# A change to a kernel

A Trainium2 kernel in raw Bass. Each change is traced through the code before it is run; then its result is given, and at the end why.

## The inputs

From the reference program:

~~~python
D_MODEL = 1024
BATCH = 1
SEQ = 512
DEPTH = 1
N_Q_HEADS = 16
N_KV_HEADS = 4
HEAD_DIM = 64
WINDOW = 128
ATTN_BLOCK = WINDOW
SSD_EXPAND = 2
D_INNER = SSD_EXPAND * D_MODEL
SSD_HEAD_DIM = 64
N_SSD_HEADS = D_INNER // SSD_HEAD_DIM
N_SSD_GROUPS = 4
D_STATE = 128
SSD_CONV = 4
CHUNK = 128
D_FF = 2816
FFN_CONV = 3
EPS = 1e-5
NEG = -1e30
Q_DIM = N_Q_HEADS * HEAD_DIM
KV_DIM = N_KV_HEADS * HEAD_DIM
BC_DIM = N_SSD_GROUPS * D_STATE
XBC_DIM = D_INNER + 2 * BC_DIM
IN_SPLITS = (Q_DIM, KV_DIM, KV_DIM, D_INNER, XBC_DIM, N_SSD_HEADS, D_MODEL, D_MODEL)
IN_DIM = sum(IN_SPLITS)
kernel_name = "hybrid_swa_sink_ssd_convffn"
_drawn_inputs = setup_inputs
def setup_inputs(seed: int = 0) -> dict:
    key = jax.random.key(seed)
    ks = jax.random.split(key, 24)
    f32 = jnp.float32
    nrm = lambda k, shape, scale: jax.random.normal(k, shape, f32) * scale
    dt0 = jnp.exp(jax.random.uniform(ks[9], (DEPTH, N_SSD_HEADS), f32,
                                     jnp.log(0.001), jnp.log(0.1)))
    return {
        "x": nrm(ks[0], (BATCH, SEQ, D_MODEL), 1.0),
        "norm1_w": 1.0 + nrm(ks[1], (DEPTH, D_MODEL), 0.02),
        "w_in": nrm(ks[2], (DEPTH, D_MODEL, IN_DIM), D_MODEL ** -0.5),
        "b_gate": nrm(ks[3], (DEPTH, 2 * D_MODEL), 0.02),
        "attn_sinks": nrm(ks[4], (DEPTH, N_Q_HEADS), 0.5),
        "w_attn_o": nrm(ks[5], (DEPTH, Q_DIM, D_MODEL), Q_DIM ** -0.5),
        "ssd_conv_w": nrm(ks[6], (DEPTH, SSD_CONV, XBC_DIM), SSD_CONV ** -0.5),
        "ssd_conv_b": nrm(ks[7], (DEPTH, XBC_DIM), 0.02),
        "dt_bias": dt0 + jnp.log(-jnp.expm1(-dt0)),
        "a_log": jnp.log(jax.random.uniform(ks[10], (DEPTH, N_SSD_HEADS), f32, 1.0, 16.0)),
        "d_skip": 1.0 + nrm(ks[11], (DEPTH, N_SSD_HEADS), 0.02),
        "ssd_norm_w": 1.0 + nrm(ks[12], (DEPTH, D_INNER), 0.02),
        "w_ssd_o": nrm(ks[13], (DEPTH, D_INNER, D_MODEL), D_INNER ** -0.5),
        "w_out": nrm(ks[14], (DEPTH, D_MODEL, D_MODEL), D_MODEL ** -0.5),
        "norm2_w": 1.0 + nrm(ks[15], (DEPTH, D_MODEL), 0.02),
        "w_up": nrm(ks[16], (DEPTH, D_MODEL, 2 * D_FF), D_MODEL ** -0.5),
        "ffn_conv_w": nrm(ks[17], (DEPTH, FFN_CONV, 2 * D_FF), FFN_CONV ** -0.5),
        "ffn_conv_b": nrm(ks[18], (DEPTH, 2 * D_FF), 0.02),
        "w_down": nrm(ks[19], (DEPTH, D_FF, D_MODEL), D_FF ** -0.5),
        "final_norm_w": 1.0 + nrm(ks[20], (D_MODEL,), 0.02),
    }
def setup_inputs(seed=0):
    import zlib
    import numpy as np
    out = dict(_drawn_inputs(seed))
    spreads = {}
    factors = {'norm1_w': 3.161,
     'b_gate': 8.0,
     'attn_sinks': 28.496,
     'ssd_conv_b': 3.838,
     'd_skip': 62.704,
     'ssd_norm_w': 5.556,
     'norm2_w': 4.27,
     'ffn_conv_b': 4.311,
     'final_norm_w': 8.709}
    for name, (base, spread) in spreads.items():
        noise = np.random.default_rng([zlib.crc32(name.encode()), seed]).standard_normal(out[name].shape)
        drawn = base * np.exp(spread * noise) if base else spread * noise
        out[name] = __import__('jax').numpy.asarray(drawn.astype(out[name].dtype))
    for name, factor in factors.items():
        out[name] = (out[name] * factor).astype(out[name].dtype)
    return out
~~~

## The kernel

This version passes the check below. Parts that the changes do not touch are left out, as marked.

~~~python
import concourse.bass as bass
from concourse import mybir
from contextlib import ExitStack
F32 = mybir.dt.float32
F32R = mybir.dt.float32r
I32 = mybir.dt.int32
ALU = mybir.AluOpType
ACT = mybir.ActivationFunctionType
AX = mybir.AxisListType
P = 128
SEQ, D = 512, 1024
NT = SEQ // P
KT = D // P
HQ, HKV, HD = 16, 4, 64
GQ = HQ // HKV
DI = 2 * D
NH, NG, NS = 32, 4, 128
HG = NH // NG
TG = DI // NG // P
XBC = DI + 2 * NG * NS
FF = 2816
FT = FF // P
EPS = 1e-5
NEG = -1e30
# ... lines 25 to 33 left out
CH = 2048
VW = HKV * HD + NH
CHUNKS = [("vd", 0), ("vd", 1), ("k", 0)] + [("q", i) for i in range(4)]
# ... lines 37 to 43 left out
SO_BANK = (0, 2, 4, 0)
# ... lines 45 to 47 left out
AT = {ch: n for n, ch in enumerate(CHUNKS)}
UP0 = AT[("up", 0)]
UP_LOOP = (1, FT // 2 - 1)
def is_loop(kind, i):
    return kind == "up" and UP_LOOP[0] <= i // 2 < UP_LOOP[1]
def opens_loop(kind, i):
    return kind == "up" and i == 2 * UP_LOOP[0]
FORM_B = ("vd", "out", "down")
DONE = {}
# ... lines 57 to 60 left out
        DONE[_c, _p] = _n
    DONE[_c] = _n
VD_ORDER = ((0, 0), (0, 1), (0, 2), (1, 0), (1, 1), (1, 2), (0, 3), (1, 3))
for _k, _ct in enumerate(VD_ORDER):
    DONE[_ct] = _k + 1
DONE[0], DONE[1] = DONE[0, 3], DONE[1, 3]
# ... lines 67 to 70 left out
    DONE[_c2, _p], DONE[_c3, _p] = DONE[_c2 - 1] + 2 * _p + 1, DONE[_c2 - 1] + 2 * _p + 2
DONE[_c2] = DONE[_c2, 3]
N_ATT = NT * HKV
N_SSD = NG * NT
SLOTS = {"PE": 2, "ACT": 3, "DVE": 3, "POOL": 1}
ATT_STAGES = (
# ... lines 77 to 80 left out
SSD_STAGES = (
# ... lines 82 to 86 left out
RIDES = {}
def ride(engine, slot, what, n):
    RIDES.setdefault((engine, slot), []).append((n, what))
def first_unit(n):
    if n < N_SSD // 2:
        return 2 * AT[("ga", 0)] + 2.125 * n
    return 2 * AT[("xs", 6)] - 1 + 1.875 * (n - N_SSD // 2)
ATT_AT = (-4.5, -3.25, -2, -0.5, 1, 2.75, 4.5, 6.25, 8, 9.75, 11.5, 12.75, 14, 15.25, 16.5, 18)
# ... lines 95 to 118 left out
def rides_at(engine, c, u, slot=0):
    return sorted(RIDES.get((engine, SLOTS[engine] * (2 * c + u) + slot), []),
                  key=lambda r: r[0] if isinstance(r[0], int) else r[0][0] * NT + NT - 1.5)
def att_step(n):
    return 2 * (n // 8) + n % 2, (n % 8) // 2
def hybrid_layer(nc, x, norm1_w, w_in, b_gate, attn_sinks, w_attn_o, ssd_conv_w, ssd_conv_b, dt_bias,
# ... lines 125 to 127 left out
    with ctx:
        base = 16512
        def sb(name, shape, kb, dt=F32):
            return nc.alloc_sbuf_tensor_at(name, shape, dt, offset=base + int(kb * 1024))
# ... lines 132 to 134 left out
        whi = sb("w_hi", [P, 2, CH], 48, F32R)
        wlo = sb("w_lo", [P, 2, CH], 64, F32R)
# ... lines 137 to 148 left out
        xnat = sb("x_nat", [P, NT, D], 112)
        xsc = sb("x_scaled", [P, 2, D], 128)
        junk = sb("junk", [P, D], 136)
# ... lines 152 to 161 left out
        S = sb("scores", [P, 2, GQ, P], 128)
# ... lines 163 to 186 left out
        fnw = sb("final_norm_row", [P, D], 16)
        fo = sb("final_out", [P, NT, D], 80)
        fjunk = sb("f_junk", [P, 512], 28)
# ... lines 190 to 196 left out
        small = sb("small", [P, 512], 197)
# ... lines 198 to 207 left out
        PS = ctx.enter_context(nc.psum_tensor("banks", [P, 8, 512], F32))
        NX = XBC // P
        PARAM_SIZES = (5 * NX, 4 * FT + 32, 4 * FT)
        CW = lambda k, t: cwh[:, k * NX + t:k * NX + t + 1]
        CB = lambda t: cwh[:, 4 * NX + t:4 * NX + t + 1]
        bg0 = 4 * FT
        snw = pcol[:, 1, bg0 + 16:bg0 + 32]
        def FW(k, j, f):
            if j:
                return fwh[:, k, bass.ds(f, 1)]
            return pcol[:, 1 + k // 2, bass.ds((k % 2) * 2 * FT + f, 1)]
        ss, sd, rs = small[:, 0:8], small[:, 8:16], small[:, 16:24]
        mx, m_, nm, rsum, es, den, rden = [small[:, 104 + 8 * k:112 + 8 * k].rearrange("p (b j) -> p b j", b=2)
                                           for k in range(7)]
        snk = small[:, 52:68]
        epsc = small[:, 68:69]
        ddt = small[:, 320:320 + NT * NH].rearrange("p (t h) -> p t h", t=NT)
        fss, fsd, frs = small[:, 80:84], small[:, 84:88], small[:, 88:92]
        gsd, grs = small[:, 172:176], small[:, 176:180]
        fhs, fhb = small[:, 160:164], small[:, 164:168]
        acs = small[:, 192:192 + NT * NH]
        hss, hsd, hrs = small[:, 92:96], small[:, 96:100], small[:, 100:104]
        acs_d = nc.dram_tensor("acs_scratch", [NH, SEQ], F32, kind="Internal").ap()
        mixa_d = nc.dram_tensor("mixa_scratch", [KT, P, SEQ], F32, kind="Internal").ap()
        gs_d = nc.dram_tensor("gs_scratch", [KT, P, SEQ], F32, kind="Internal").ap()
        PARAM_ROWS = [
            (stage[0:96, 0, :], ssd_conv_w[0].rearrange("k (t p) -> (k t) p", p=P)),
            (stage[96:120, 0, :], ssd_conv_b[0].rearrange("(t p) -> t p", p=P)),
# ... lines 236 to 242 left out
            (dskb[:, :], d_skip[0].unsqueeze(0).broadcast_to([P, NH])),
            (snk, attn_sinks[0].unsqueeze(0).broadcast_to([P, HQ])),
        ]
        def sem(name):
            return ctx.enter_context(nc.semaphore(name))
        n1_in, n2_in, n1_spread = sem("norm1_in"), sem("norm2_in"), sem("norm1_spread")
        n1_copy, n1_pad = sem("norm1_copied"), sem("norm1_padded")
        x_in = [sem(f"x_in{t}") for t in range(NT)]
        params_in = sem("params_in")
        w_in_slot = [sem(f"w_loaded{i}") for i in range(2)]
        w_rounded, w_split = sem("w_rounded"), sem("w_split")
        consts = sem("consts")
        pcols_t, pcols = sem("param_transposed"), sem("params_ready")
        gemm_done = sem("gemm_done")
        n_sq, n_sd, n_rs, n_sc, n_tp, n_hi, n_lo = [sem("n_" + s) for s in (
            "squared", "root", "rstd", "scaled", "transposed", "hi", "lo")]
# ... lines 259 to 282 left out
        so_g, so_a, so_hi, so_lo = [sem("so_" + s) for s in ("gated", "added", "hi", "lo")]
        h_in = sem("h_x_in")
        h_add = sem("h_added")
        u_acc, u_tap, u_tanh, u_silu, u_mul, u_hi, u_lo = [sem("up_" + s) for s in (
            "bias", "tap", "tanh", "silu", "mul", "hi", "lo")]
        dn_add = sem("down_added")
        f_sq, f_sd, f_rs, f_pre, f_left, f_right, fnw_in = [sem("final_" + s) for s in (
            "squared", "root", "rstd", "left_weighted", "left_out", "right_out", "row_in")]
        f_st, f_bias = sem("final_stored"), sem("final_first_half")
        win = w_in[0]
        def down_tiles(i):
            sizes = (3, 3, 4, 4, 4, 4)
            kc = i % 6
            return sum(sizes[:kc]), sizes[kc]
        def chunk_dmas(c):
            kind, i = CHUNKS[c]
            slot = raw[:, c % 2, :]
            def cols(w, k0, nk, c0, nc_):
                return w[k0 * P:(k0 + nk) * P, c0:c0 + nc_].rearrange("(t p) n -> p t n", p=P)
            a = slot.rearrange("p (t n) -> p t n", t=KT)
# ... lines 303 to 339 left out
        def tiles_in(c):
            kind, i = CHUNKS[c]
            if kind == "vd":
                return 4, VW
            if kind == "down":
                return down_tiles(i)[1], 512
            return (4, 512) if kind == "out" else (KT, 256)
        def halves(c):
            n, w = tiles_in(c)
            return (0, (n // 2) * w), ((n // 2) * w, n * w)
# ... lines 350 to 355 left out
        def first_pair(it):
            return isinstance(it, int) and it == 0
        def tile_of(buf, f):
            return buf[:, f, :] if isinstance(f, int) else buf[:, bass.ds(f, 1), :].rearrange("p one l -> p (one l)")
        block = ctx.enter_context(nc.Block())
        @block.sync
        def _(eng):
            def load_up(it, j):
                c = UP0 + j
                slot = raw[:, c % 2, :].rearrange("p (t n) -> p t n", t=KT)
                eng.wait_ge(w_split, 4 * it + 2 * (c - 1))
                src = w_up[0][:, bass.ds(256 * it + j * FF, 256)].rearrange("(t p) n -> p t n", p=P)
                eng.dma_start(slot, src).then_inc(w_in_slot[c % 2], 16)
            for c in range(len(CHUNKS)):
                if opens_loop(*CHUNKS[c]):
                    with eng.Fori(*UP_LOOP) as it:
                        for j in range(2):
                            load_up(it, j)
                if is_loop(*CHUNKS[c]):
                    continue
                for t in ((0,), (1, 2, 3))[c] if c < 2 else ():
                    eng.dma_start(xnat[:, t, :], x[0, t * P:(t + 1) * P, :]).then_inc(x_in[t], 16)
                if c >= 2:
                    eng.wait_ge(w_split, 2 * (c - 1))
                for dst, src in chunk_dmas(c):
                    eng.dma_start(dst, src).then_inc(w_in_slot[c % 2], 16)
                if c == 1:
                    for dst, src in PARAM_ROWS:
                        eng.dma_start(dst, src).then_inc(params_in, 16)
                if c == AT[("so", (2, 1))]:
                    eng.wait_ge(gemm_done, DONE[AT[("gs", 3)]])
                    eng.dma_start(h[:, :, :], x[0].rearrange("(t p) n -> p t n", p=P)).then_inc(h_in, 16)
                if c == AT[("out", 3)]:
                    eng.wait_ge(gemm_done, DONE[AT[("so", (3, 1))]])
                    eng.dma_start(n2row[:, :], norm2_w[0].unsqueeze(0).broadcast_to([P, D])).then_inc(n2_in, 16)
                if c == AT[("down", 3)]:
                    eng.wait_ge(gemm_done, DONE[AT[("up", 21)]])
                    eng.dma_start(fnw[:, :], final_norm_w.unsqueeze(0).broadcast_to([P, D])).then_inc(fnw_in, 16)
            for t in range(NT):
                for nh in range(2) if t == NT - 1 else (slice(0, 2),):
                    if t < NT - 1 or nh == 0:
                        eng.wait_ge(f_left, t + 1)
                    if t < NT - 1 or nh == 1:
                        eng.wait_ge(f_right, t + 1)
                    cols = slice(0, D) if t < NT - 1 else slice(nh * 512, nh * 512 + 512)
                    eng.dma_start(out[0, t * P:(t + 1) * P, cols], fo[:, t, cols]).then_inc(f_st, 16)
            eng.wait_ge(f_st, 16 * (NT + 1))
        @block.gpsimd
        def _(eng):
            n = [0]
            def made(ins):
                n[0] += 1
                ins.then_inc(consts, 1)
# ... lines 409 to 473 left out
        def _(eng):
            A = nc.scalar
            def split(c, pairs=0):
                eng.wait_ge(w_in_slot[c % 2], 16 * pairs + loads_before[c])
                if c >= 4:
                    eng.wait_ge(gemm_done, 4 * pairs + DONE[c - 2])
                for lo_, hi_ in halves(c):
                    A.activation(whi[:, c % 2, lo_:hi_], raw[:, c % 2, lo_:hi_], ACT.Copy).then_inc(w_rounded, 1)
            def norm_square(t, k, src, scratch, total, root):
                if k:
                    eng.wait_ge(n_sq, k)
                A.activation(scratch, src[:, t, :], ACT.Square, accum_out=total[:, t:t + 1]).then_inc(n_sq, 1)
                eng.wait_ge(n_sq, k + 1)
                A.activation(root[:, t:t + 1], total[:, t:t + 1], ACT.Sqrt, bias=epsc, scale=1.0 / D).then_inc(n_sd, 1)
            def norm_round(t, k, hi):
                for hf in range(2):
                    eng.wait_ge(n_tp, 2 * k + hf + 1)
                    A.activation(hi[:, hf * KT // 2:(hf + 1) * KT // 2, t * P:(t + 1) * P],
                                 PS[:, 4 + 2 * (t % 2) + hf, :].rearrange("p (k l) -> p k l", l=P),
                                 ACT.Copy).then_inc(n_hi, 1)
            def rides(c, u, slot):
                for n, what in rides_at("ACT", c, u, slot):
# ... lines 496 to 575 left out
                    elif what == "squares":
                        g, cc = n // NT, n % NT
                        eng.wait_ge(d_y, n + 1)
                        A.activation(yo[:, :].rearrange("p (i l) -> p i l", i=TG),
                                     sz[:, TG * g:TG * g + TG, cc * P:(cc + 1) * P], ACT.Square).then_inc(d_sq, 1)
                    elif what == "group_norm":
                        gg, part = n
                        f = TG * gg + part - 1
                        if part == 0:
                            eng.wait_ge(d_sum, gg + 1)
                            if gg:
                                eng.wait_ge(g_w, TG * gg)
                            A.activation(gsd, PS[:, 7, 0:NT], ACT.Sqrt, bias=epsc, scale=1.0 / (TG * P)).then_inc(g_sd, 1)
                        elif part <= TG:
                            eng.wait_ge(g_w, f + 1)
                            A.activation(y_hi[:, f, :], sz[:, f, :], ACT.Copy).then_inc(g_hi, 1)
            def up_unit(it, j, u):
                b = 2 * j + u
                dst = (cacc, ga2)[j][:, u, :]
                eng.wait_ge(gemm_done, 4 * it + DONE[UP0 + j, u])
                if not first_pair(it):
                    eng.wait_ge(u_lo if j else u_mul, 2 * it + (u - 1))
                A.activation(dst, PS[:, b, :], ACT.Identity, bias=FW(3, j, 2 * it + u),
                             scale=FW(2, j, 2 * it + u)).then_inc(u_acc, 1)
                if j:
                    eng.wait_ge(u_tap, 8 * it + 2 * (2 * j + u) + 2)
                    A.activation(cth[:, u, :], ga2[:, u, :], ACT.Tanh).then_inc(u_tanh, 1)
                    eng.wait_ge(u_mul, 2 * it + u + 1)
                    A.activation(tile_of(act_hi, 2 * it + u), ga2[:, u, :], ACT.Copy).then_inc(u_hi, 1)
            eng.dma_start(n1row[N1P:N1P + 1, :], norm1_w[0].unsqueeze(0)).then_inc(n1_in, 16)
            eng.wait_ge(consts, 1)
            A.activation(small[:, 168:169], epsc, ACT.Sqrt).then_inc(n_tab, 1)
            def square_x(t):
                eng.wait_ge(x_in[t], 16)
                norm_square(t, t, xnat, junk[:, :], ss, sd)
            def round_x(t, hf):
                eng.wait_ge(n_tp, 2 * t + hf + 1)
                A.activation(xn_hi[:, hf * KT // 2:(hf + 1) * KT // 2, t * P:(t + 1) * P],
                             PS[:, 4 + 2 * (t % 2) + hf, :].rearrange("p (k l) -> p k l", l=P),
                             ACT.Copy).then_inc(n_hi, 1)
            def round_w(c, hf):
                if hf == 0:
                    eng.wait_ge(w_in_slot[c], loads_before[c])
                lo_, hi_ = halves(c)[hf]
                A.activation(vhi[:, c, lo_:hi_], raw[:, c, lo_:hi_], ACT.Copy).then_inc(w_rounded, 1)
            square_x(0)
            round_w(0, 0)
            round_w(0, 1)
            eng.wait_ge(n_sc, 1)
            A.activation(n1all[:, :], PS[:, 2, :], ACT.Copy).then_inc(n1_copy, 1)
            round_x(0, 0)
            square_x(1)
# ... lines 628 to 639 left out
            for c, (kind, i) in enumerate(CHUNKS):
# ... lines 641 to 650 left out
                for u in range(2):
                    rides(c, u, 0)
                    if kind in ("k", "q"):
                        eng.wait_ge(gemm_done, DONE[c, u])
                        if kind == "k":
                            A.activation(kT[:, u, :], PS[:, u, :], ACT.Copy).then_inc(qk_ready, 1)
                        else:
                            A.activation(qT[:, 2 * i + u, :], PS[:, u, :], ACT.Copy,
                                         scale=HD ** -0.5).then_inc(qk_ready, 1)
                    elif kind in ("bc", "xs"):
                        t = 2 * i + u + (16 if kind == "bc" else 0)
                        eng.wait_ge(gemm_done, DONE[c, u])
                        if k_conv == 0:
                            eng.wait_ge(pcols, 11)
# ... lines 665 to 681 left out
                    elif kind == "ga":
# ... lines 683 to 686 left out
                        A.activation(cth[:, u, :], PS[:, u, :], ACT.Tanh, scale=0.5,
                                     bias=bgh[:, 2 * i + u:2 * i + u + 1]).then_inc(g_tanh, 1)
                    elif kind == "gs":
                        eng.wait_ge(gemm_done, DONE[c, u])
                        eng.wait_ge(z_out, k_z)
                        if i:
                            eng.wait_ge(gs_sp[u], 16 * i)
                        A.activation(cth[:, u, :], PS[:, u, :], ACT.Tanh, scale=0.5,
                                     bias=bgh[:, 8 + 2 * i + u:8 + 2 * i + u + 1]).then_inc(gs_tanh, 1)
                    elif kind == "so" and i[1] == 1:
                        f = 2 * i[0] + u
                        eng.wait_ge(so_a, f + 1)
                        A.activation(mix_hi[:, f, :], cacc[:, u, :], ACT.Copy, scale=0.5).then_inc(so_hi, 1)
                    elif kind == "up":
                        up_unit(i // 2, i % 2, u)
                    if kind not in ("bc", "xs"):
                        rides(c, u, 1)
                    if kind == "vd" and i == 1 and u == 1:
                        eng.wait_ge(params_in, 16 * len(PARAM_ROWS))
                        A.activation(nA[:, :], nA[:, :], ACT.Exp).then_inc(spa, 1)
                        eng.wait_ge(spc, 1)
                        A.activation(sp[0][:, :], sp[0][:, :], ACT.Exp, scale=-1.0).then_inc(spa, 1)
                    rides(c, u, 2)
                if kind == "out" and i == 3:
# ... lines 711 to 720 left out
                if kind == "down" and i == 8:
                    for t in range(NT):
                        eng.wait_ge(dn_add, t + 1)
                        if t:
                            eng.wait_ge(f_sq, t)
                        A.activation(fjunk[:, :], h[:, t, 0:512], ACT.Square, accum_out=fhs[:, t:t + 1]).then_inc(f_sq, 1)
            for t in range(NT):
                eng.wait_ge(dn_add, NT + t + 1)
                if t == 0:
                    eng.wait_ge(f_bias, 1)
                eng.wait_ge(f_sq, NT + t)
                A.activation(fjunk[:, :], h[:, t, 512:D], ACT.Square, accum_out=fss[:, t:t + 1]).then_inc(f_sq, 1)
                eng.wait_ge(f_sq, NT + t + 1)
                A.activation(fsd[:, t:t + 1], fss[:, t:t + 1], ACT.Sqrt, bias=fhb[:, t:t + 1], scale=1.0 / D).then_inc(f_sd, 1)
                eng.wait_ge(f_rs, t + 1)
                eng.wait_ge(f_pre, t + 1)
                A.activation(fo[:, t, 0:512], fo[:, t, 0:512], ACT.Identity, scale=frs[:, t:t + 1]).then_inc(f_left, 1)
        @block.vector
        def _(eng):
            V = nc.vector
            def bcast(cols, n, width):
                return cols.unsqueeze(2).broadcast_to([P, n, width])
            def split(c, pairs=0):
                for k, (lo_, hi_) in enumerate(halves(c)):
                    eng.wait_ge(w_rounded, 4 * pairs + (2 * c + k + 1))
                    V.tensor_tensor(wlo[:, c % 2, lo_:hi_], raw[:, c % 2, lo_:hi_], f32(whi[:, c % 2, lo_:hi_]),
                                    ALU.subtract).then_inc(w_split, 1)
            def norm_scale(t, k, src, root, inv, dst, row):
                eng.wait_ge(n_sd, k + 1)
                V.reciprocal(inv[:, t:t + 1], root[:, t:t + 1]).then_inc(n_rs, 1)
                eng.wait_ge(n_rs, k + 1)
                if t == 0:
                    eng.wait_ge(n2_in, 16)
                eng.wait_ge(n_tp, 2 * (k - 1))
                V.scalar_tensor_tensor(out=dst[:, t % 2, :], in0=src[:, t, :], scalar=inv[:, t:t + 1], in1=row[:, :],
                                       op0=ALU.mult, op1=ALU.mult).then_inc(n_sc, 1)
            def norm_lo(t, k, hi, lo):
                for hf in range(2):
                    eng.wait_ge(n_hi, 2 * k + hf + 1)
                    part = (slice(0, P), slice(hf * KT // 2, (hf + 1) * KT // 2), slice(t * P, (t + 1) * P))
                    V.tensor_tensor(lo[part], PS[:, 4 + 2 * (t % 2) + hf, :].rearrange("p (k l) -> p k l", l=P),
                                    f32(hi[part]), ALU.subtract).then_inc(n_lo, 1)
            def final_right(t):
                eng.wait_ge(f_rs, t + 1)
                V.scalar_tensor_tensor(out=fo[:, t, 512:D], in0=h[:, t, 512:D], scalar=frs[:, t:t + 1],
                                       in1=fnw[:, 512:D], op0=ALU.mult, op1=ALU.mult).then_inc(f_right, 1)
            n_yo = n_yx = n_stm = 0
            def rides(c, u, slot):
                nonlocal n_yo, n_yx, n_stm
                for n, what in rides_at("DVE", c, u, slot):
                    if what == "group_norm":
                        gg, part = n
                        f = TG * gg + part - 1
                        if part == 0:
                            eng.wait_ge(g_sd, gg + 1)
                            if gg:
                                eng.wait_ge(g_bc, gg)
                            V.reciprocal(grs, gsd).then_inc(g_rs, 1)
                        else:
                            if part <= TG:
# ... lines 781 to 791 left out
                    if what == "cumulated_decay":
                        eng.wait_ge(acs_tp, 1)
                        V.tensor_scalar(nacs[:, :, :].rearrange("p t h -> p (t h)"), PS[:, 3, 0:NT * NH],
                                        -1.0, None, ALU.mult).then_inc(acs_nat, 1)
                        V.tensor_copy(acs, PS[:, 3, 0:NT * NH]).then_inc(acs_nat, 1)
                        V.tensor_copy(cdec[:, :, :].rearrange("p t h -> p (t h)"),
                                      PS[:, 3, NT * NH:2 * NT * NH]).then_inc(acs_nat, 1)
                        eng.wait_ge(acs_nat, 3)
                        V.tensor_tensor(ddt, cdec[:, :, :], nacs[:, :, :], ALU.add).then_inc(d_dd, 1)
                    elif what == "end_decays":
                        eng.wait_ge(d_de, 1)
# ... lines 803 to 929 left out
            def rest_of_x(t, hf):
                eng.wait_ge(n_hi, N1_AT[t, hf])
                part = (slice(0, P), slice(hf * KT // 2, (hf + 1) * KT // 2), slice(t * P, (t + 1) * P))
                V.tensor_tensor(xn_lo[part], PS[:, 4 + 2 * (t % 2) + hf, :].rearrange("p (k l) -> p k l", l=P),
                                f32(xn_hi[part]), ALU.subtract).then_inc(n_lo, 1)
            def rest_of_w(c, hf):
                lo_, hi_ = halves(c)[hf]
                eng.wait_ge(w_rounded, 2 * c + hf + 1)
                V.tensor_tensor(vlo[:, c, lo_:hi_], raw[:, c, lo_:hi_], f32(vhi[:, c, lo_:hi_]),
                                ALU.subtract).then_inc(w_split, 1)
# ... lines 940 to 963 left out
            for c, (kind, i) in enumerate(CHUNKS):
# ... lines 965 to 984 left out
                if kind == "vd" and i == 1:
# ... lines 986 to 988 left out
                    eng.wait_ge(pcols, 3)
                    V.tensor_scalar(cwh[:, 0:5 * NX], pcol[:, 0, 0:5 * NX], 0.5, None, ALU.mult).then_inc(pcols, 1)
                    V.tensor_scalar(bgh[:, :], pcol[:, 1, bg0:bg0 + 16], 0.5, None, ALU.mult).then_inc(pcols, 1)
                    for k in range(4):
                        o = (k % 2) * 2 * FT + FT
                        V.tensor_scalar(fwh[:, k, :], pcol[:, 1 + k // 2, o:o + FT], 0.5, None, ALU.mult).then_inc(pcols, 1)
                    for hh in range(2):
                        V.tensor_copy(dsk[hh * HD:(hh + 1) * HD, :], dskb[hh * HD:(hh + 1) * HD, hh:NH:2]).then_inc(pcols, 1)
                    X = dtr[:, :, :].rearrange("p t h -> p (t h)")
                    e, z, w, pl, r, q_ = (s_[:, :] for s_ in sp)
                    eng.wait_ge(v_ready, 2 * NT)
                    V.tensor_scalar(q_, X, -1.0, None, ALU.mult).then_inc(spd, 1)
                    eng.wait_ge(spd, 1)
                    V.tensor_tensor(e, X, q_, ALU.max).then_inc(spc, 1)
                if kind == "k":
                    eng.wait_ge(spa, 2)
                    def chained(ins):
                        nonlocal n_sp
                        n_sp += 1
                        ins.then_inc(spd, 1)
                        eng.wait_ge(spd, n_sp + 1)
# ... lines 1010 to 1023 left out
                if kind == "down" and i == 9:
                    eng.wait_ge(f_sq, NT)
                    V.tensor_scalar(fhb, fhs, 1.0 / D, EPS, ALU.mult, ALU.add).then_inc(f_bias, 1)
                    eng.wait_ge(fnw_in, 16)
                    for t in range(NT):
                        V.tensor_tensor(fo[:, t, 0:512], h[:, t, 0:512], fnw[:, 0:512], ALU.mult).then_inc(f_pre, 1)
                if kind in FORM_B and kind != "vd":
                    add, nh, last = (h_add, i // 2, i % 2 == 1) if kind == "out" else (dn_add, i // 6, i % 6 == 5)
                    if last:
                        for t in range(NT):
                            eng.wait_ge(gemm_done, DONE[c, t])
                            if kind == "out" and nh == 0 and t == 0:
                                eng.wait_ge(h_in, 16)
                            hv = h[:, t, nh * 512:nh * 512 + 512]
                            V.tensor_tensor(hv, hv, PS[:, (4, 0)[nh] + t, :], ALU.add).then_inc(add, 1)
                            if kind == "out" and nh == 1:
                                if t == NT - 1:
                                    norm_scale(t, NT + t, h, hsd, hrs, hsc, n2row)
                                    split(c + 2)
                                if t:
                                    norm_lo(t - 1, NT + t - 1, hn_hi, hn_lo)
# ... lines 1045 to 1048 left out
                            if kind == "down" and nh == 1:
                                if t:
                                    final_right(t - 1)
                                eng.wait_ge(f_sd, t + 1)
                                V.reciprocal(frs[:, t:t + 1], fsd[:, t:t + 1]).then_inc(f_rs, 1)
                        if kind == "out" and nh == 1:
                            norm_lo(NT - 1, 2 * NT - 1, hn_hi, hn_lo)
                    continue
                for u in range(2):
# ... lines 1058 to 1061 left out
                    if kind in ("bc", "xs"):
# ... lines 1063 to 1065 left out
                        for back in (1, 2, 3):
                            if back > 1:
                                eng.wait_ge(c_tap, 3 * k_conv + back - 1)
                            V.scalar_tensor_tensor(out=acc[:, back:SEQ], in0=b[:, 0:SEQ - back], scalar=CW(3 - back, t),
                                                   in1=acc[:, back:SEQ], op0=ALU.mult, op1=ALU.add).then_inc(c_tap, 1)
                        rides(c, u, 1)
                        eng.wait_ge(c_tanh, k_conv + 1)
                        dst = bc[:, t - 16, :] if kind == "bc" else xs[:, t, :]
                        V.scalar_tensor_tensor(out=dst, in0=cth[:, u, :], scalar=1.0, in1=acc,
                                               op0=ALU.add, op1=ALU.mult).then_inc(c_out, 1)
                        k_conv += 1
                    elif kind == "z":
# ... lines 1078 to 1080 left out
                        V.scalar_tensor_tensor(out=sz[:, 2 * i + u, :], in0=cth[:, u, :], scalar=1.0, in1=b,
                                               op0=ALU.add, op1=ALU.mult).then_inc(z_out, 1)
                        k_z += 1
                    elif kind == "ao":
                        eng.wait_ge(gemm_done, DONE[c, u])
                        eng.wait_ge(g_tanh, 2 * i + u + 1)
                        if i:
# ... lines 1088 to 1106 left out
        def _(eng):
            T = nc.tensor
            freed_by = {}
            def take(b, sem_, value):
                if b in freed_by:
                    eng.wait_ge(*freed_by[b])
                freed_by[b] = (sem_, value)
            def three(out_, w, m, first, last):
                T.matmul(out_, w[0], m[0], start=first, stop=False)
                T.matmul(out_, w[0], m[1], start=False, stop=False)
                return T.matmul(out_, w[1], m[0], start=False, stop=last)
            def norm_transposes(t, k, src):
                b = 4 + 2 * (t % 2)
                eng.wait_ge(n_sc, NT + k + 1)
                for hf in range(2):
                    take(b + hf, n_lo, 2 * k + hf + 1)
                    for j in range(4):
                        kt = 4 * hf + j
                        ins = T.transpose(PS[:, b + hf, j * P:(j + 1) * P], src[:, t % 2, kt * P:(kt + 1) * P], ident[:, :])
                    ins.then_inc(n_tp, 1)
# ... lines 1127 to 1248 left out
            def up_unit(it, j, u):
                c = UP0 + j
                eng.wait_ge(u_tap, 8 * it + 2 * (2 * j + u) - 6)
                for kt in range(KT):
                    if u == 0 and kt in (0, KT // 2):
                        eng.wait_ge(w_split, 4 * it + 2 * c + 1 + (kt > 0))
                    w_ = slice(kt * 256 + u * P, kt * 256 + (u + 1) * P)
                    ins = three(PS[:, 2 * j + u, :], (whi[:, c % 2, w_], wlo[:, c % 2, w_]),
                                (hn_hi[:, kt, :], hn_lo[:, kt, :]), kt == 0, kt == KT - 1)
                ins.then_inc(gemm_done, 1)
            def warm(n):
                for _ in range(n):
                    T.matmul(PS[:, 0, 0:P], ones[:, :], ones[:, :], start=True, stop=True)
            def turn_x(t, hf):
                b = 4 + 2 * (t % 2) + hf
                eng.wait_ge(n_sc, 2 * t + hf + 1)
                take(b, n_lo, N1_AT[t, hf])
                for j in range(4):
                    kt = 4 * hf + j
                    ins = T.transpose(PS[:, b, j * P:(j + 1) * P], xsc[:, t % 2, kt * P:(kt + 1) * P], ident[:, :])
                ins.then_inc(n_tp, 1)
            def vd_block(c, t):
                if c == 0:
                    take(t, v_ready, 2 * (t + 1))
                eng.wait_ge(n_lo, N1_AT[t, c])
                tok = slice(t * P, (t + 1) * P)
                for kt in range(4):
                    if t == 0 and kt in (0, 2):
                        eng.wait_ge(w_split, 2 * c + 1 + (kt > 0))
                    cols_ = slice(kt * VW, (kt + 1) * VW)
                    ins = three(PS[:, t, 0:VW], (xn_hi[:, 4 * c + kt, tok], xn_lo[:, 4 * c + kt, tok]),
                                (vhi[:, c, cols_], vlo[:, c, cols_]), c == 0 and kt == 0, c == 1 and kt == 3)
                ins.then_inc(gemm_done, 1)
# ... lines 1282 to 1310 left out
            for c, (kind, i) in enumerate(CHUNKS):
# ... lines 1312 to 1329 left out
                if kind in FORM_B:
# ... lines 1331 to 1336 left out
                    else:
# ... lines 1338 to 1340 left out
                        took = dn_add
                        eng.wait_ge(u_lo, k0 + nk)
                    nth = {"out": i // 2, "down": i // 6}[kind]
                    cs = (c - 1, c) if (kind, i) == ("out", 3) else (c,)
                    for t in range(NT):
                        if first:
                            take(b0 + t, took, NT * nth + t + 1)
                        for ck in cs:
                            kb = k0 - 4 * (c - ck)
                            tok = slice(t * P, (t + 1) * P)
                            for kt in range(nk):
                                if t == 0 and kt in (0, half):
                                    eng.wait_ge(w_split, 2 * ck + 1 + (kt > 0))
                                cols_ = slice(kt * width, (kt + 1) * width)
                                ins = three(PS[:, b0 + t, 0:width], (mh[:, kb + kt, tok], ml[:, kb + kt, tok]),
                                            (whi[:, ck % 2, cols_], wlo[:, ck % 2, cols_]),
                                            first and ck == cs[0] and kt == 0, last and ck == c and kt == nk - 1)
                            ins.then_inc(gemm_done, 1)
                        if len(cs) == 2 and t:
                            norm_transposes(t - 1, NT + t - 1, hsc)
                    continue
                for u in range(2):
                    b, k0, first, last = u, 0, True, True
# ... lines 1364 to 1411 left out
_INS = ["x", "norm1_w", "w_in", "b_gate", "attn_sinks", "w_attn_o", "ssd_conv_w", "ssd_conv_b", "dt_bias",
        "a_log", "d_skip", "ssd_norm_w", "w_ssd_o", "w_out", "norm2_w", "w_up", "ffn_conv_w", "ffn_conv_b",
        "w_down", "final_norm_w"]
def kernel(**inputs):
# ... lines 1416 to 1421 left out
    for name in _INS:
        a = _np.ascontiguousarray(inputs[name])
        arrays[f"in_{name}"] = a
        args.append(nc.dram_tensor(f"in_{name}", a.shape, _mybir.dt.from_np(a.dtype), kind="ExternalInput").ap())
    out = nc.dram_tensor("out_0", (1, SEQ, D), F32, kind="ExternalOutput").ap()
# ... lines 1427 to 1430 left out
~~~

## The check

Each version is built for the chip and then run in the instruction-level simulator with its race detector on. The run must end, and the outputs must be finite and agree with the reference within bounds. A version can fail by a data race, a semaphore race, a deadlock, NaN or inf, wrong values, a read of memory that it has not written, or a refusal by the build. The simulator fills memory that was never written with NaN and refuses most reads of bytes that still belong to an earlier tile. The race detector takes semaphore waits and drains, with what follows from them, as order. Queue order serves between TensorE's matmuls and transposes, except in the row-tile case below; on another engine it does not order a compute instruction's write after an earlier compute instruction's read, whatever the distance. It also counts as data races, when nothing orders them, two engines on one PSUM bank and 32-partition quadrant, reads included; two matmuls from different row tiles of one tiling mode into one bank and quadrant; and two Pool instructions in which different Q7 cores both read or both write the same 16 partitions, the cores being counted from each operand's start partition. A wait on an engine's compute instruction covers its earlier compute instructions. Most reads of SBUF or PSUM bytes last written under another tensor's name are refused, padding included.

## Change 1, to the kernel above

~~~diff
--- before.py
+++ after.py
@@ -223,9 +223,10 @@
         epsc = small[:, 68:69]
         ddt = small[:, 320:320 + NT * NH].rearrange("p (t h) -> p t h", t=NT)
         fss, fsd, frs = small[:, 80:84], small[:, 84:88], small[:, 88:92]
-        gsd, grs = small[:, 172:176], small[:, 176:180]
+        gsd, grs = small[:, 174:178], small[:, 178:182]
         fhs, fhb = small[:, 160:164], small[:, 164:168]
         acs = small[:, 192:192 + NT * NH]
+        fpart = small[:, 171:173]
         hss, hsd, hrs = small[:, 92:96], small[:, 96:100], small[:, 100:104]
         acs_d = nc.dram_tensor("acs_scratch", [NH, SEQ], F32, kind="Internal").ap()
         mixa_d = nc.dram_tensor("mixa_scratch", [KT, P, SEQ], F32, kind="Internal").ap()
@@ -246,6 +247,7 @@
         def sem(name):
             return ctx.enter_context(nc.semaphore(name))
         n1_in, n2_in, n1_spread = sem("norm1_in"), sem("norm2_in"), sem("norm1_spread")
+        x_left_in, n_left = sem("x_left_in0"), sem("n_left_squared")
         n1_copy, n1_pad = sem("norm1_copied"), sem("norm1_padded")
         x_in = [sem(f"x_in{t}") for t in range(NT)]
         params_in = sem("params_in")
@@ -286,8 +288,8 @@
         u_acc, u_tap, u_tanh, u_silu, u_mul, u_hi, u_lo = [sem("up_" + s) for s in (
             "bias", "tap", "tanh", "silu", "mul", "hi", "lo")]
         dn_add = sem("down_added")
-        f_sq, f_sd, f_rs, f_pre, f_left, f_right, fnw_in = [sem("final_" + s) for s in (
-            "squared", "root", "rstd", "left_weighted", "left_out", "right_out", "row_in")]
+        f_sq, f_sd, f_rs, f_pre, f_left, f_right, f_part, f_early, fnw_in = [sem("final_" + s) for s in (
+            "squared", "root", "rstd", "left_weighted", "left_out", "right_out", "part_biased", "summed_but_last", "row_in")]
         f_st, f_bias = sem("final_stored"), sem("final_first_half")
         win = w_in[0]
         def down_tiles(i):
@@ -374,6 +376,10 @@
                 if is_loop(*CHUNKS[c]):
                     continue
                 for t in ((0,), (1, 2, 3))[c] if c < 2 else ():
+                    if t == 0:
+                        eng.dma_start(xnat[:, 0, 0:512], x[0, 0:P, 0:512]).then_inc(x_left_in, 16)
+                        eng.dma_start(xnat[:, 0, 512:D], x[0, 0:P, 512:D]).then_inc(x_in[0], 16)
+                        continue
                     eng.dma_start(xnat[:, t, :], x[0, t * P:(t + 1) * P, :]).then_inc(x_in[t], 16)
                 if c >= 2:
                     eng.wait_ge(w_split, 2 * (c - 1))
@@ -392,13 +398,11 @@
                     eng.wait_ge(gemm_done, DONE[AT[("up", 21)]])
                     eng.dma_start(fnw[:, :], final_norm_w.unsqueeze(0).broadcast_to([P, D])).then_inc(fnw_in, 16)
             for t in range(NT):
-                for nh in range(2) if t == NT - 1 else (slice(0, 2),):
-                    if t < NT - 1 or nh == 0:
-                        eng.wait_ge(f_left, t + 1)
-                    if t < NT - 1 or nh == 1:
-                        eng.wait_ge(f_right, t + 1)
-                    cols = slice(0, D) if t < NT - 1 else slice(nh * 512, nh * 512 + 512)
-                    eng.dma_start(out[0, t * P:(t + 1) * P, cols], fo[:, t, cols]).then_inc(f_st, 16)
+                if t < NT - 1:
+                    eng.wait_ge(f_left, t + 1)
+                eng.wait_ge(f_right, t + 1)
+                cols = slice(0, D) if t < NT - 1 else slice(256, D)
+                eng.dma_start(out[0, t * P:(t + 1) * P, cols], fo[:, t, cols]).then_inc(f_st, 16)
             eng.wait_ge(f_st, 16 * (NT + 1))
         @block.gpsimd
         def _(eng):
@@ -605,6 +609,17 @@
             eng.dma_start(n1row[N1P:N1P + 1, :], norm1_w[0].unsqueeze(0)).then_inc(n1_in, 16)
             eng.wait_ge(consts, 1)
             A.activation(small[:, 168:169], epsc, ACT.Sqrt).then_inc(n_tab, 1)
+            def square_x0():
+                left, bias = small[:, 169:170], small[:, 170:171]
+                eng.wait_ge(x_left_in, 16)
+                A.activation(junk[:, 0:512], xnat[:, 0, 0:512], ACT.Square, accum_out=left).then_inc(n_left, 1)
+                eng.wait_ge(n_left, 1)
+                A.activation(bias, left, ACT.Identity, bias=epsc, scale=1.0 / D).then_inc(n_left, 1)
+                eng.wait_ge(x_in[0], 16)
+                A.activation(junk[:, 512:D], xnat[:, 0, 512:D], ACT.Square, accum_out=ss[:, 0:1]).then_inc(n_sq, 1)
+                eng.wait_ge(n_left, 2)
+                eng.wait_ge(n_sq, 1)
+                A.activation(sd[:, 0:1], ss[:, 0:1], ACT.Sqrt, bias=bias, scale=1.0 / D).then_inc(n_sd, 1)
             def square_x(t):
                 eng.wait_ge(x_in[t], 16)
                 norm_square(t, t, xnat, junk[:, :], ss, sd)
@@ -618,7 +633,7 @@
                     eng.wait_ge(w_in_slot[c], loads_before[c])
                 lo_, hi_ = halves(c)[hf]
                 A.activation(vhi[:, c, lo_:hi_], raw[:, c, lo_:hi_], ACT.Copy).then_inc(w_rounded, 1)
-            square_x(0)
+            square_x0()
             round_w(0, 0)
             round_w(0, 1)
             eng.wait_ge(n_sc, 1)
@@ -729,6 +744,19 @@
                 if t == 0:
                     eng.wait_ge(f_bias, 1)
                 eng.wait_ge(f_sq, NT + t)
+                if t == NT - 1:
+                    A.activation(fjunk[:, 0:256], h[:, t, 512:768], ACT.Square, accum_out=fss[:, t:t + 1]).then_inc(f_sq, 1)
+                    eng.wait_ge(dn_add, NT + t + 2)
+                    A.activation(fjunk[:, 256:512], h[:, t, 768:D], ACT.Square, accum_out=fpart[:, 0:1]).then_inc(f_sq, 1)
+                    eng.wait_ge(f_sq, NT + t + 2)
+                    eng.wait_ge(f_part, 1)
+                    A.activation(fsd[:, t:t + 1], fpart[:, 0:1], ACT.Sqrt, bias=fpart[:, 1:2], scale=1.0 / D).then_inc(f_sd, 1)
+                    eng.wait_ge(f_rs, t + 1)
+                    eng.wait_ge(f_pre, NT)
+                    A.activation(fo[:, t, 0:256], fo[:, t, 0:256], ACT.Identity, scale=frs[:, t:t + 1]).then_inc(f_left, 1)
+                    eng.wait_ge(f_left, NT)
+                    eng.dma_start(out[0, t * P:(t + 1) * P, 0:256], fo[:, t, 0:256]).then_inc(f_st, 16)
+                    break
                 A.activation(fjunk[:, :], h[:, t, 512:D], ACT.Square, accum_out=fss[:, t:t + 1]).then_inc(f_sq, 1)
                 eng.wait_ge(f_sq, NT + t + 1)
                 A.activation(fsd[:, t:t + 1], fss[:, t:t + 1], ACT.Sqrt, bias=fhb[:, t:t + 1], scale=1.0 / D).then_inc(f_sd, 1)
@@ -762,8 +790,23 @@
                                     f32(hi[part]), ALU.subtract).then_inc(n_lo, 1)
             def final_right(t):
                 eng.wait_ge(f_rs, t + 1)
+                if t == NT - 1:
+                    eng.wait_ge(f_pre, NT + 2)
+                    V.tensor_scalar(fo[:, t, 256:D], fo[:, t, 256:D], frs[:, t:t + 1], None, ALU.mult).then_inc(f_right, 1)
+                    return
                 V.scalar_tensor_tensor(out=fo[:, t, 512:D], in0=h[:, t, 512:D], scalar=frs[:, t:t + 1],
                                        in1=fnw[:, 512:D], op0=ALU.mult, op1=ALU.mult).then_inc(f_right, 1)
+            def last_quarter(k, t=NT - 1):
+                cols = slice(512 + 256 * k, 768 + 256 * k)
+                if k == 0:
+                    eng.wait_ge(f_early, 1)
+                V.tensor_tensor(h[:, t, cols], h[:, t, cols], PS[:, 4 + k, 256 * k:256 * k + 256], ALU.add).then_inc(dn_add, 1)
+                eng.wait_ge(dn_add, NT + t + 1 + k)
+                V.tensor_tensor(fo[:, t, cols], h[:, t, cols], fnw[:, cols], ALU.mult).then_inc(f_pre, 1)
+                if k == 0:
+                    eng.wait_ge(f_sq, NT + t + 1)
+                    V.scalar_tensor_tensor(out=fpart[:, 1:2], in0=fss[:, t:t + 1], scalar=1.0 / D, in1=fhb[:, t:t + 1],
+                                           op0=ALU.mult, op1=ALU.add).then_inc(f_part, 1)
             n_yo = n_yx = n_stm = 0
             def rides(c, u, slot):
                 nonlocal n_yo, n_yx, n_stm
@@ -1027,6 +1070,9 @@
                     eng.wait_ge(fnw_in, 16)
                     for t in range(NT):
                         V.tensor_tensor(fo[:, t, 0:512], h[:, t, 0:512], fnw[:, 0:512], ALU.mult).then_inc(f_pre, 1)
+                if kind == "down" and i == 10:
+                    eng.wait_ge(gemm_done, DONE[c, NT - 1])
+                    V.tensor_tensor(h[:, NT - 1, 512:D], h[:, NT - 1, 512:D], PS[:, NT - 1, :], ALU.add).then_inc(f_early, 1)
                 if kind in FORM_B and kind != "vd":
                     add, nh, last = (h_add, i // 2, i % 2 == 1) if kind == "out" else (dn_add, i // 6, i % 6 == 5)
                     if last:
@@ -1035,6 +1081,14 @@
                             if kind == "out" and nh == 0 and t == 0:
                                 eng.wait_ge(h_in, 16)
                             hv = h[:, t, nh * 512:nh * 512 + 512]
+                            if kind == "down" and nh == 1 and t == NT - 1:
+                                last_quarter(0)
+                                final_right(t - 1)
+                                eng.wait_ge(gemm_done, DONE[c, t] + 1)
+                                last_quarter(1)
+                                eng.wait_ge(f_sd, t + 1)
+                                V.reciprocal(frs[:, t:t + 1], fsd[:, t:t + 1]).then_inc(f_rs, 1)
+                                break
                             V.tensor_tensor(hv, hv, PS[:, (4, 0)[nh] + t, :], ALU.add).then_inc(add, 1)
                             if kind == "out" and nh == 1:
                                 if t == NT - 1:
@@ -1348,13 +1402,24 @@
                         for ck in cs:
                             kb = k0 - 4 * (c - ck)
                             tok = slice(t * P, (t + 1) * P)
+                            ends = last and not (kind == "down" and t == NT - 1) or kind == "down" and (i, t) in ((5, NT - 1), (10, NT - 1))
+                            if kind == "down" and i == 11 and t == NT - 1:
+                                take(4, dn_add, NT)
+                                take(5, dn_add, NT)
+                                for n0 in (0, 256):
+                                    for kt in range(nk):
+                                        cols_ = slice(kt * width + n0, kt * width + n0 + 256)
+                                        ins = three(PS[:, 4 + n0 // 256, n0:n0 + 256], (mh[:, kb + kt, tok], ml[:, kb + kt, tok]),
+                                                    (whi[:, c % 2, cols_], wlo[:, c % 2, cols_]), kt == 0, kt == nk - 1)
+                                    ins.then_inc(gemm_done, 1)
+                                continue
                             for kt in range(nk):
                                 if t == 0 and kt in (0, half):
                                     eng.wait_ge(w_split, 2 * ck + 1 + (kt > 0))
                                 cols_ = slice(kt * width, (kt + 1) * width)
                                 ins = three(PS[:, b0 + t, 0:width], (mh[:, kb + kt, tok], ml[:, kb + kt, tok]),
                                             (whi[:, ck % 2, cols_], wlo[:, ck % 2, cols_]),
-                                            first and ck == cs[0] and kt == 0, last and ck == c and kt == nk - 1)
+                                            first and ck == cs[0] and kt == 0, ends and ck == c and kt == nk - 1)
                             ins.then_inc(gemm_done, 1)
                         if len(cs) == 2 and t:
                             norm_transposes(t - 1, NT + t - 1, hsc)
~~~

### Trace

1. The hunks in order.
- a. `gsd, grs` move to `small` 174:178 and 178:182; new `fpart` is 171:173.
- b. New semaphores `x_left_in`, `n_left`, `f_part`, `f_early`.
- c. Sync: x tile 0 loads as two halves, 0:512 on `x_left_in` and 512:D on `x_in[0]`.
- d. Sync: the last tile's store covers only 256:D, after `f_right`.
- e. ACT: `square_x0` replaces `square_x(0)`, using `small` 169, 170 and the halves of `junk`.
- f. ACT: tile 3 squares in quarters, scales `fo[:,3,0:256]` and stores it.
- g. DVE: `final_right(3)` scales 256:D; `last_quarter` reads banks 4 and 5.
- h. DVE: at down chunk 10, bank 3 is added into `h[:,3,512:D]` on `f_early`.
- i. DVE: the t=3 branch of chunk 11.
- j. PE: new `ends`; tile 3 of chunk 11 goes to banks 4 and 5 with two `gemm_done` increments.

2. Columns of `small`. The printed views are 52:69, 0:24, 80:104, 104:160 (`mx` to `rden`), 160:168, 168:169, then the new 169, 170, 171:173, 174:182, `acs` from 192 and `ddt` from 320. No two printed views overlap. `left` and `bias` are written in `square_x0` before their reads; `fpart` is written by the second quarter's `accum_out` and by `last_quarter(0)`. All keep the name `small`. The writer of `epsc` and the reader of `grs` are left out; `square_x0` follows `eng.wait_ge(consts, 1)` on ACT.

3. `square_x0`. Is each read ordered? The Square of the left half waits `x_left_in >= 16` and takes `n_left` to 1. The Identity waits for 1, writes left/D + EPS and takes `n_left` to 2. The right Square waits `x_in[0]` and takes `n_sq` to 1. The Sqrt waits for both and gives sqrt(right/D + left/D + EPS), the old value. `n_sq` and `n_sd` still stand at 1 after tile 0. `norm_square(1, ...)` waits `n_sq >= 1` before overwriting `junk`, and that wait covers the earlier left Square. The DVE reader of `xnat[:,0,:]` sits in `scale_x`, which is left out. A reader that waits for `n_sd` inherits both loads through ACT.

4. Semaphore totals at the end.
- `dn_add`: 1 to 4 in chunk 5, 5 to 7 for t=0..2 of chunk 11, 8 and 9 from the quarters.
- `f_sq`: 4, then 5 to 7, then 8 and 9.
- `f_pre`: 4, then 5 and 6.
- `f_st`: four sync stores and one ACT store give 80, equal to `16 * (NT + 1)`. It has one wait, for the full total.
- `gemm_done`: the two quarters give `DONE[c,3]` and `DONE[c,3] + 1`, given one increment per earlier tile. The building of `DONE` is partly left out. Down chunk 11 is the last printed use.

5. Is `final_right(3)` still called? The `break` in hunk i skips nothing that called it: the old loop only called `final_right(t - 1)`, yet the passing sync code waited `f_right >= 4`. A call for t=3 therefore lies after the loop, in left-out lines. It waits `f_rs >= 4` and `f_pre >= 6`, which covers the writes of `fo[:,3,256:D]`. ACT scales the disjoint 0:256 after `f_rs >= 4` and `f_pre >= 4`.

6. Deadlock in the tail? DVE waits `DONE[c,3]` and `f_early`, adds quarter 0 (`dn_add` 8), waits for 8, multiplies, then waits `f_sq >= 8`. ACT needs `dn_add >= 8` and `f_sq >= 7`; before that, its t=2 trip needs `f_rs >= 3`, issued in DVE's t=2 trip. `f_sq` reaches 8, so `f_part` is 1. `final_right(2)` needs `f_rs >= 3`. Quarter 1 gives `dn_add` 9, ACT squares (`f_sq` 9), the Sqrt gives `f_sd` 4 and the reciprocal gives `f_rs` 4. The chain runs to its end.

7. Arithmetic of tile 3. `fpart[:,1]` is `fss/D + fhb`, where `fhb` is left/D + EPS. The Sqrt adds the last quarter over D. `fhb` was written on DVE; ACT waited `f_bias >= 1` at t=0 and DVE's wait for `f_sq >= 8` inherits that order. `h[:,3,512:D]` gets chunks 6 to 10 from bank 3 and chunk 11 from the quarters. The weight slice `kt*512 + n0` matches `h` columns 512+n0, and `PS[:, 4+k, 256k:256k+256]` matches what PE writes. Each quarter has its own bank and `start` at kt 0, with 256 fp32 columns.

8. Bank 3 at chunk 10. DVE reads it after `DONE[c,3]` of chunk 10. Does PE write bank 3 later? In chunk 11, t=3 takes the `continue` and goes to banks 4 and 5, while t=0..2 write banks 0 to 2. The later write of 512:768 waits `f_early`. Quarter 1's read of 768:D comes after the waits on `f_early` and `dn_add >= 8`. The earlier writer of `h` was the out chunk's `h_add`, long covered through the norm and matmul chain.

9. Banks 4 and 5. In the nh=0 phase DVE reads `PS[:, 4 + t]` with `dn_add` t+1. The new `take(4, dn_add, NT)` waits for the previous entry, (`dn_add`, 1), and `take(5, ...)` for (`dn_add`, 2), which free those reads. Of these two banks, DVE reads bank 4 only while PE writes bank 5. The Trainium skill, PSUM — Partial Sum Buffer, states that collisions are per bank and quadrant and raise a hardware error, so the banks must differ, and here they do. The `w_split` waits of chunk 11 were made at t=0 on the same PE queue.

10. `ends`. For out it equals `last`. For down it is true at i=5 for all t, at (10,3), and at i=11 for t<3. At i=5, t=3 the second clause restores it. Every group still closes once.

11. Same-engine neighbours. On ACT, quarter 0 writes `fjunk[:,0:256]` after `f_sq >= 7`; quarter 1 writes 256:512, disjoint from it and still after the t=2 Square. On DVE, the chunk-10 add touches no bytes that the chunk-9 multiplies read (0:512). ACT's read of `h[:,3,512:768]` follows `dn_add >= 8`, with no later write. Does `fo` 512:D get written earlier than before? It follows `gemm_done` of the final matmuls, so an aliased matmul operand matters: `last_quarter(0)` writes `fo[:,3,512:768]` while quarter 1's matmuls run. `fo` begins at 80 KiB with 4 KiB per tile, so these bytes are 94 to 95 KiB. `whi` and `wlo` span 48 to 80 KiB. `fo[:,3,0:512]` at 92 to 94 KiB is already written at chunk 9. The placement of `act_hi` and its low part is left out, so an overlap cannot be shown from printed lines.

12. Stores. The ACT DMA waits `f_left >= 4` on its own queue and is a plain fp32 copy, legal on HWDGE. Sync's 256:D store waits `f_right >= 4`. The DRAM ranges are disjoint and cover the row.

13. Weighing. No printed line yields a race, a hang or a wrong value. The riskiest new access is the PE write into banks 4 and 5, closed by `take(4, dn_add, NT)` and `take(5, dn_add, NT)`, with `eng.wait_ge(gemm_done, DONE[c, t] + 1)` ordering the read of bank 5. Residual risk lies in the unseen placements. The forecast is a pass.

Verdict before the run: it passes the check (chance of passing: 80 in 100).

### Result

The version passed the check. It also gave the right result on a Trainium2 chip.

## Why change 1 passed

A near version failed with a data race:

~~~text
PsumBankConflict: PSUM bank conflict (core 0): DVE READ(banks) and the earlier PE WRITE(banks) both use PSUM bank 4, partitions 0-31, and nothing orders them: the earlier instruction is PE instruction #4727 and engine DVE is only synchronized with PE instructions through #4715.
Prior Instruction I-8462 :  PE Matmult out=[dt.float32@banks_set+2304:[[4096, 128], [1, 256]]] in=[dt.float32r@w_hi_52_set+1792:[[4096, 128], [1, 256]], dt.float32r@act_lo_110_set+11136:[[11264, 128], [1, 128]]] start_tensor_calc=False stop_tensor_calc=True tile_size=(128, 128) tile_position=(0, 0)  update:S[gemm_done]++1
[cut]
~~~

From that version to this one:

~~~diff
--- before.py
+++ after.py
@@ -801,5 +801,5 @@
                 if k == 0:
                     eng.wait_ge(f_early, 1)
-                V.tensor_tensor(h[:, t, cols], h[:, t, cols], PS[:, 4, 256 * k:256 * k + 256], ALU.add).then_inc(dn_add, 1)
+                V.tensor_tensor(h[:, t, cols], h[:, t, cols], PS[:, 4 + k, 256 * k:256 * k + 256], ALU.add).then_inc(dn_add, 1)
                 eng.wait_ge(dn_add, NT + t + 1 + k)
                 V.tensor_tensor(fo[:, t, cols], h[:, t, cols], fnw[:, cols], ALU.mult).then_inc(f_pre, 1)
@@ -1406,8 +1406,9 @@
                             if kind == "down" and i == 11 and t == NT - 1:
                                 take(4, dn_add, NT)
+                                take(5, dn_add, NT)
                                 for n0 in (0, 256):
                                     for kt in range(nk):
                                         cols_ = slice(kt * width + n0, kt * width + n0 + 256)
-                                        ins = three(PS[:, 4, n0:n0 + 256], (mh[:, kb + kt, tok], ml[:, kb + kt, tok]),
+                                        ins = three(PS[:, 4 + n0 // 256, n0:n0 + 256], (mh[:, kb + kt, tok], ml[:, kb + kt, tok]),
                                                     (whi[:, c % 2, cols_], wlo[:, c % 2, cols_]), kt == 0, kt == nk - 1)
                                     ins.then_inc(gemm_done, 1)
~~~

The weakest place is the last tile of down chunk 11, whose two 256-column quarters are read by DVE one at a time. `last_quarter(0)` runs after `eng.wait_ge(gemm_done, DONE[c, t])`, which covers only the first quarter's matmuls; PE may still be accumulating the second.

The rule comes from the Trainium skill, PSUM — Partial Sum Buffer: two engines on one bank and quadrant collide even on disjoint columns. The check counts this as a data race.

This version keeps the two apart by bank. PE writes `PS[:, 4 + n0 // 256, n0:n0 + 256]` and DVE reads `PS[:, 4 + k, 256 * k:256 * k + 256]`. Bank 5 is read only after `eng.wait_ge(gemm_done, DONE[c, t] + 1)`, and `take(5, dn_add, NT)` orders PE's writes after the chunk-5 read of that bank.

The near version put both quarters in bank 4. Its message names a PE write at `banks_set+2304`, which is 4 × 512 + 256: bank 4, columns 256:512, the second quarter. It is the closing matmul, with `stop_tensor_calc=True` and the `gemm_done` increment. DVE was synchronized through #4715, not #4727; the gap of 12 equals 4 tiles × 3 matmuls, one quarter. The DVE reader is cut from the message and is likely the add in `last_quarter(0)`.

The trace in hindsight. Step 9 decided it: PE writes bank 5 while DVE reads bank 4, and the near version's conflict confirms that this separation matters. One clause is false. Step 11 says that the write of `fo` 512:D "follows `gemm_done` of the final matmuls"; for 512:768 it follows only `DONE[c, t]`, the first quarter, as the rest of that sentence itself says.

Several steps rested on left-out lines. Step 2 lacked the writer of `epsc` and the reader of `grs`, step 3 lacked `scale_x`, and step 4 lacked part of `DONE`. Step 5 inferred an unseen `final_right(3)` call. Step 8 asserted the `h_add` chain without tracing it. Step 9 took the earlier `freed_by` entries (`dn_add`, 1) and (`dn_add`, 2) from an unprinted `b0`. Step 11 left open an overlap of `fo` with the matmul operands.

The pass and the right result on a chip show that none of these gave a hang, a flagged race or wrong values.

To carry over. When a matmul output is split into pieces so that DVE or ACT reads the first while PE still writes the next, check that the pieces lie in different PSUM banks or quadrants, since disjoint columns do not suffice. Check too that each newly used bank is freed from its earlier reader by a wait.
